# A change to a kernel

A Trainium2 kernel in raw Bass. Each change is traced through the code before it is run; then its result is given, and at the end why.

## The inputs

From the reference program:

~~~python
D_MODEL = 1024
BATCH = 1
SEQ = 2048
DEPTH = 1
CHUNK = 64
WINDOW = 128
WIN_CHUNKS = WINDOW // CHUNK
A_HEADS = 8
A_KV_HEADS = 2
A_HEAD_DIM = 64
A_GROUP = A_HEADS // A_KV_HEADS
A_WIDTH = A_HEADS * A_HEAD_DIM
A_KV_WIDTH = A_KV_HEADS * A_HEAD_DIM
B_HEADS = 4
B_KEY_DIM = 64
B_VAL_DIM = 128
B_QK_WIDTH = B_HEADS * B_KEY_DIM
B_WIDTH = B_HEADS * B_VAL_DIM
B_GATE_RANK = 16
B_GATE_NORM = 16.0
N_BRANCHES = 2
RMS_EPS = 1e-6
NEG_INF = -1e30
SPLIT_SIZES = (A_WIDTH, A_KV_WIDTH, A_KV_WIDTH, A_WIDTH,
               B_QK_WIDTH, B_QK_WIDTH, B_WIDTH, B_WIDTH,
               B_GATE_RANK, N_BRANCHES * D_MODEL)
D_IN = (A_WIDTH + 2 * A_KV_WIDTH + A_WIDTH + 2 * B_QK_WIDTH + 2 * B_WIDTH
        + B_GATE_RANK + N_BRANCHES * D_MODEL)
kernel_name = "hybrid_swa_sink_gla_adaln"
_drawn_inputs = setup_inputs
def setup_inputs(seed: int = 0) -> dict:
    key = jax.random.key(seed)
    ks = jax.random.split(key, 14)
    f32 = jnp.float32
    x = jax.random.normal(ks[0], (BATCH, SEQ, D_MODEL), f32)
    c = jax.random.normal(ks[1], (BATCH, D_MODEL), f32)
    ada_w = jax.random.normal(ks[2], (DEPTH, D_MODEL, 3 * D_MODEL), f32) * (0.5 * D_MODEL ** -0.5)
    ada_b = jax.random.normal(ks[3], (DEPTH, 3 * D_MODEL), f32) * 0.02
    norm_g = 1.0 + 0.02 * jax.random.normal(ks[4], (DEPTH, D_MODEL), f32)
    w_in = jax.random.normal(ks[5], (DEPTH, D_MODEL, D_IN), f32) * (D_MODEL ** -0.5)
    w_alpha = jax.random.normal(ks[6], (DEPTH, B_GATE_RANK, B_QK_WIDTH), f32) * (B_GATE_RANK ** -0.5)
    b_alpha = jax.random.normal(ks[7], (DEPTH, B_QK_WIDTH), f32) * 0.1
    sinks = jax.random.normal(ks[8], (DEPTH, A_HEADS), f32) * 0.5
    head_norm_g = 1.0 + 0.02 * jax.random.normal(ks[9], (DEPTH, B_VAL_DIM), f32)
    w_branch_a = jax.random.normal(ks[10], (DEPTH, A_WIDTH, D_MODEL), f32) * (A_WIDTH ** -0.5)
    w_branch_b = jax.random.normal(ks[11], (DEPTH, B_WIDTH, D_MODEL), f32) * (B_WIDTH ** -0.5)
    w_out = jax.random.normal(ks[12], (DEPTH, D_MODEL, D_MODEL), f32) * (D_MODEL ** -0.5)
    final_norm_g = 1.0 + 0.02 * jax.random.normal(ks[13], (D_MODEL,), f32)
    return {"x": x, "c": c, "ada_w": ada_w, "ada_b": ada_b, "norm_g": norm_g,
            "w_in": w_in, "w_alpha": w_alpha, "b_alpha": b_alpha, "sinks": sinks,
            "head_norm_g": head_norm_g, "w_branch_a": w_branch_a, "w_branch_b": w_branch_b,
            "w_out": w_out, "final_norm_g": final_norm_g}
def setup_inputs(seed=0):
    import zlib
    import numpy as np
    out = dict(_drawn_inputs(seed))
    spreads = {}
    factors = {'ada_b': 5.238,
     'norm_g': 8.0,
     'b_alpha': 8.0,
     'sinks': 8.0,
     'head_norm_g': 29.23,
     'final_norm_g': 7.645}
    for name, (base, spread) in spreads.items():
        noise = np.random.default_rng([zlib.crc32(name.encode()), seed]).standard_normal(out[name].shape)
        drawn = base * np.exp(spread * noise) if base else spread * noise
        out[name] = __import__('jax').numpy.asarray(drawn.astype(out[name].dtype))
    for name, factor in factors.items():
        out[name] = (out[name] * factor).astype(out[name].dtype)
    return out
~~~

## The kernel

This version passes the check below. Parts that the changes do not touch are left out, as marked.

~~~python
import numpy as np
import concourse.bass as bass
from concourse import mybir
P = 128
D = 1024
SEQ = 2048
NT = 512
TILES = SEQ // NT
KB_D = D // P
TB = NT // P
CHUNK = 64
A_HEADS, A_GROUP, A_DIM = 8, 4, 64
# ... lines 13 to 16 left out
MASKED = 1e33
SINK_SCALE = 8.0
RSQRT_MAGIC = 0x5F3759DF
QA, KA, VA, GA, QB, KB, VB, GB, ZA, ZM = 0, 512, 640, 768, 1280, 1536, 1792, 2304, 2816, 2832
PANELS = [
    ("w_in", [(QA, 512)]),
    ("w_in", [(KA, 256), (QB, 256)]),
    ("w_in", [(GA, 512)]),
    ("w_in", [(KB, 256), (ZA, RANK)]),
    ("w_in", [(VB, 512)]),
# ... lines 27 to 36 left out
P_QA, P_KVQ, P_GA, P_KZ, P_VB, P_GB = range(6)
P_ZM = (6, 7, 9, 10)
P_BR = (8, 11)
P_OUT = (12, 13)
SLOTS = 4 * len(PANELS)
DUOS = 4 * len(PANELS)
RING = 7
# ... lines 44 to 49 stand in the diff
          final_g, ada_b_row, ident_in, suffix_in, chunks_in, dist_in, out):
    F32, F32R, I32 = mybir.dt.float32, mybir.dt.float32r, mybir.dt.int32
    ACT, ALU, AX = mybir.ActivationFunctionType, mybir.AluOpType, mybir.AxisListType
    KIB = 1024
    cursor = [(nc.sbuf_base + 63) // 64 * 64]
    def place(name, shape, dt=F32, at=None):
        size = 4 * int(np.prod(shape[1:]))
        offset = cursor[0] if at is None else at
        if at is None:
            cursor[0] += (size + 31) // 32 * 32
        return nc.alloc_sbuf_tensor_at(name, shape, dt, offset=offset)
    def region(kib):
        at = cursor[0]
        cursor[0] += kib * KIB
        return at
    r_h, r_y, r_qv, r_hi, r_lo = region(32), region(32), region(16), region(16), region(16)
    h_hi = place("h_hi", [P, KB_D, NT], F32R, at=r_h)
    h_lo = place("h_lo", [P, KB_D, NT], F32R, at=r_h + 16 * KIB)
# ... lines 68 to 71 left out
    res = place("res", [P, TB, D], at=r_y)
    squares = place("squares", [P, D], at=r_y + 16 * KIB)
# ... lines 74 to 77 left out
    xn = place("xn", [P, TB, D], at=r_qv)
# ... lines 79 to 81 left out
    qbT = place("qbT", [P, 2, NT], at=r_lo)
    kb = place("kb", [P, TB, 256], at=r_lo + 4 * KIB)
    la = place("la", [P, TB, 256], at=r_lo + 8 * KIB)
    lscr = place("lscr", [P, TB, 256], at=r_lo + 12 * KIB)
    m_lo = place("m_lo", [P, KB_D, NT], F32R, at=r_lo)
    ada_ss = [place(f"ada_ss{k}", [P, 2 * D], at=(r_h if k < 4 else r_y) + 8 * KIB * (k % 4)) for k in range(KB_D)]
    ada_gt = [place(f"ada_gt{k}", [P, D], at=r_hi + 4 * KIB * k) for k in range(KB_D)]
    w_split = place("w_split_hi", [P, RING, 2, 512], F32R)
    w_split_lo = place("w_split_lo", [P, RING, 2, 512], F32R)
    stage = [place(f"stage{i}", [P, 2, 512]) for i in range(STAGES)]
    kT = place("kT", [P, CHUNK + NT])
# ... lines 93 to 95 left out
    ident = place("ident", [P, P])
    suffix = place("suffix", [P, P])
    chunks = place("chunks", [P, 2])
    gate_row = place("gate_row", [P, D])
    final_row = place("final_row", [P, D])
# ... lines 101 to 110 stand in the diff
        a = used[0]
        used[0] += n
# ... lines 113 to 119 stand in the diff
    rs_x, rs_o, rs_f = cell(4), cell(16), cell(4)
    rs_m, rs_t = cell(16), cell(16)
# ... lines 122 to 124 left out
    acc = [psum(f"acc{i}", [P, 512]) for i in range(2)]
    ps_s = psum("ps_s", [P, 4, 256])
# ... lines 127 to 137 stand in the diff
        m_plain m_hi_ready m_ready res_ready res_squared result_ready
# ... lines 139 to 150 stand in the diff
     m_plain, m_hi_ready, m_ready, res_ready, res_squared, result_ready,
     dve_step, act_step, pool_step, pe_turn, pool_turn) = (S[n] for n in names)
    CONSTS = 12
    def may_fill(t, f):
        return t * (FILLS // 2) + (f // 2 + 1)
    def filled(t, f):
        return t * FILLS + (f + 1)
    def w_src(panel, duo):
        matrix = PANELS[panel][0]
        if matrix == "w_br":
            return (w_br_a if duo < 2 else w_br_b), 2 * P * (duo % 2)
        return (w_in if matrix == "w_in" else w_out), 2 * P * duo
# ... lines 163 to 196 stand in the diff
                    pool.wait_ge(stage_loaded[s], t * (16 * loads_tile[s]) + 16 * loads_upto[d])
                    pool.wait_ge(w_used, t * DUOS + (d + 1))
                    pool.sem_inc(pool_turn, 1)
                    if d // 4 == P_QA:
                        def split_as(z, k):
                            return z[:, r, k, :].rearrange("p (j g e) -> p j g e", g=2, j=4)
                        parts = [(split_as(w_split, k), split_as(w_split_lo, k),
                                  stage[s][:, k, :].rearrange("p (g j e) -> p j g e", g=2, j=4)) for k in range(2)]
                    else:
                        parts = [(w_split[:, r, :, :n], w_split_lo[:, r, :, :n], stage[s][:, :, :n])]
# ... lines 207 to 209 left out
                    pool.wait_ge(pool_step, t * DUOS + (d + 1))
                    for hi, lo, raw in parts:
                        last = nc.gpsimd.tensor_tensor(lo, raw, hi.bitcast(F32), ALU.subtract)
                    last.then_inc(w_ready, 1)
# ... lines 214 to 246 stand in the diff
                    mm(o, a_hi, b_lo, start=False, stop=False)
                    return first, mm(o, a_lo, b_hi, start=False, stop=stop)
                def weights(panel, k, cols):
                    r = (4 * panel + k // 2) % RING
                    return w_split[:, r, k % 2, cols], w_split_lo[:, r, k % 2, cols]
                def fill(f, panel, ks, first, last_fill, step, ready=None):
                    pe.wait_ge(acc_free[f % 2], may_fill(t, f))
# ... lines 254 to 260 stand in the diff
                        if first and k == 0:
                            product.then_inc(w_used, 1)
# ... lines 263 to 266 left out
                    last.then_inc(acc_full, 1)
                def transposed(panel, f, c0, b, ks, first, last_fill, ready=None):
                    b_hi, b_lo = b
                    def step(k, start, stop):
                        w_hi, w_lo = weights(panel, k, slice(c0, c0 + P))
                        return three(acc[f % 2][:], w_hi, w_lo, b_hi[:, k, :], b_lo[:, k, :], start, stop)
                    fill(f, panel, ks, first, last_fill, step, ready)
                def by_token(panel, f, i, n, a, first, last_fill, ready=None):
                    a_hi, a_lo = a
                    tok = slice(i * P, (i + 1) * P)
                    def step(k, start, stop):
                        w_hi, w_lo = weights(panel, k, slice(0, n))
                        return three(acc[f % 2][:, :n], a_hi[:, k, tok], a_lo[:, k, tok], w_hi, w_lo, start, stop)
                    fill(f, panel, ks_all, first, last_fill, step, ready)
                def evacuated(f):
                    pe.wait_ge(acc_free[f % 2], may_fill(t, f) + 1)
                ks_all = list(range(KB_D))
                h = (h_hi, h_lo)
                def dense(s):
                    panel, b = s // 4, s % 4
                    f = first_fill(s)
                    first, last_fill = b == 0, b == 3
# ... lines 289 to 305 stand in the diff
                        transposed(panel, f, b * P, h, ks_all, first, last_fill)
                    elif panel in P_BR:
# ... lines 308 to 313 left out
                    else:
                        by_token(panel, f, b, 512, (m_hi, m_lo), first, last_fill,
                                 ready=(m_ready, lambda k: k + 1, True) if panel == P_OUT[0] and first else None)
# ... lines 317 to 322 stand in the diff
                    else:
                        pe.wait_ge(scores_read, t * 8 + u)
                    rows = slice(g * A_DIM, (g + 1) * A_DIM)
                    for j in range(A_GROUP):
# ... lines 327 to 334 stand in the diff
                    for half, c0 in ((0, P), (1, 0)):
                        for j in range(A_GROUP):
                            last = nc.tensor.transpose(ps_t[:, half, j * P:(j + 1) * P],
                                                       probs[:, u % 2, j, c0:c0 + P], ident[:])
                    last.then_inc(ptrans_full, 1)
# ... lines 340 to 346 stand in the diff
                    pe.wait_ge(ptrans_dve, t * 8 + (u + 1))
                    vc = slice(g * A_DIM, (g + 1) * A_DIM)
# ... lines 349 to 353 left out
                def y_transpose(n):
# ... lines 355 to 360 left out
                    src = ya if n < 4 else yb
# ... lines 362 to 402 left out
                def read_state(i):
# ... lines 404 to 409 left out
                    pe.sem_inc(pe_turn, 1)
                    for c2 in range(2):
                        tok = slice(i * P + c2 * CHUNK, i * P + (c2 + 1) * CHUNK)
# ... lines 413 to 416 left out
                                      qbT[rows, hp, tok], state[rows, (2 * i + c2) % 4, hp * P:(hp + 1) * P],
                                      start=True, stop=True)
# ... lines 419 to 430 stand in the diff
                        decay_logits()
                    if s == 19:
# ... lines 433 to 435 left out
                        key_values(s - 20)
                    if 21 <= s < 25:
# ... lines 438 to 451 stand in the diff
                if t is None:
                    dve.wait_ge(dve_step, steps[0])
                else:
                    dve.wait_ge(dve_step, t * DVE_TILE + (DVE_BEFORE + steps[0]))
# ... lines 456 to 485 stand in the diff
            V.memset(zaT[:], 1.0)
# ... lines 487 to 512 stand in the diff
            with dve.Fori(0, TILES) as t:
                def freed(f):
                    dve.wait_ge(acc_free[f % 2], may_fill(t, f) + 1)
                def gate(f, b, out_):
                    dve.wait_ge(gate_tanh, t * 8 + (b + 1))
                    V.scalar_tensor_tensor(out_, tmp[:, b % 2, :], 1.0, acc[f % 2][:], ALU.add, ALU.mult
                                           ).then_inc(acc_free[f % 2], 1)
                def bias_and_max(u):
                    pair, g, b = u // 2, u % 2, u % 2
                    dve.wait_ge(scores_full, t * 8 + (u + 1))
                    for j in range(A_GROUP):
                        slope = 2.0 ** -(A_GROUP * g + j + 1)
                        last = V.scalar_tensor_tensor(probs[:, b, j, CHUNK:256], dist[:, 1 if pair else 0, :],
                                                      -SINK_SCALE * slope, ps_s[:, j, 0:WIN], ALU.mult, ALU.add)
                    last.then_inc(scores_read, 1)
                    dve.wait_ge(scores_read, t * 8 + (u + 1))
                    link(V.tensor_reduce(out=maxs[:, u, :], in_=probs[:, b, :, CHUNK:256], op=ALU.max, axis=AX.X), t)
                    link(V.tensor_tensor(maxs[:, u, :], maxs[:, u, :], sink8[:, 4 * g:4 * g + 4], ALU.max), t)
                    V.tensor_tensor(esink[:, u, :], sink8[:, 4 * g:4 * g + 4], maxs[:, u, :], ALU.subtract)
                    V.tensor_scalar(nmax[:, u, :], maxs[:, u, :], -1.0 / SINK_SCALE, None, ALU.mult).then_inc(negmax, 1)
# ... lines 533 to 539 left out
                def scale_and_gate(u):
# ... lines 541 to 544 left out
                    for j in range(A_GROUP):
                        cols = slice((A_GROUP * g + j) * A_DIM, (A_GROUP * g + j + 1) * A_DIM)
# ... lines 547 to 549 left out
                def y_low(n):
                    dve.wait_ge(yT_hi_ready, t * 8 + (n + 1))
                    V.scalar_tensor_tensor(y_lo[:, n, :], ps_t[:, n % 2, :], 0.5 if n < 4 else half_g,
                                           y_hi[:, n, :].bitcast(F32), ALU.mult, ALU.subtract).then_inc(yT_ready, 1)
                def update_state(i):
                    dve.wait_ge(kv_full, t * 4 + (i + 1))
                    for c2 in range(2):
                        ch = 2 * i + c2
                        for hp in range(2):
                            cols = slice(hp * P, (hp + 1) * P)
# ... lines 560 to 562 left out
                                                          ALU.mult, ALU.add)
                        if c2 == 0:
# ... lines 565 to 570 stand in the diff
                        freed(first_fill(4 * P_ZM[2 * q + 1] + 2))
                        freed(first_fill(4 * P_ZM[2 * q + 1] + 3))
                    if n >= 2:
                        dve.wait_ge(m_ready, t * 8 + (n - 1))
                    dve.wait_ge(acc_full, filled(t, f))
                    V.scalar_tensor_tensor(tmp[:, j % 2, :], gate_a[:, j, :], 1.0, acc[f % 2][:], ALU.add, ALU.mult
                                           ).then_inc(acc_free[f % 2], 1)
                    dve.wait_ge(acc_full, filled(t, f + 1))
                    V.scalar_tensor_tensor(tmp2[:, j % 2, :], gate_b[:, j, :], 1.0, acc[(f + 1) % 2][:], ALU.add, ALU.mult
                                           ).then_inc(acc_free[(f + 1) % 2], 1)
                    freed(f)
                    freed(f + 1)
                    V.tensor_tensor(tmp[:, j % 2, :], tmp[:, j % 2, :], tmp2[:, j % 2, :], ALU.add).then_inc(m_plain, 1)
                    dve.wait_ge(m_hi_ready, t * 8 + (n + 1))
                    V.tensor_tensor(m_lo[:, n, :], tmp[:, j % 2, :], m_hi[:, n, :].bitcast(F32), ALU.subtract
                                    ).then_inc(m_ready, 1)
                for s in range(SLOTS):
# ... lines 588 to 590 left out
                    if panel == P_KVQ and b < 2 or panel == P_KZ:
                        dve.wait_ge(acc_full, filled(t, f))
# ... lines 593 to 599 stand in the diff
                    if panel == P_GA:
                        gate(f, b, ya[:, b, :])
# ... lines 602 to 615 stand in the diff
                    if s == 18:
                        dve.wait_ge(log_ready, t + 1)
                        V.scalar_tensor_tensor(la[:], ps_s[:], 0.0, lscr[:], ALU.min, ALU.subtract).then_inc(la_ready, 1)
# ... lines 619 to 621 left out
                    if s == 19:
                        dve.wait_ge(decay_ready, t + 1)
                        V.tensor_tensor(kb[:], kb[:], lscr[:], ALU.mult).then_inc(kb_ready, 1)
# ... lines 625 to 642 left out
                    if 27 <= s < 31:
# ... lines 644 to 653 stand in the diff
                        dve.wait_ge(acc_full, filled(t, f))
# ... lines 655 to 669 stand in the diff
            A = nc.scalar.activation
            steps = [0]
            ACT_BEFORE, ACT_TILE = 3, 5
            def link(ins, t=None):
                ins.then_inc(act_step, 1)
                steps[0] += 1
                if t is None:
                    act.wait_ge(act_step, steps[0])
                else:
                    act.wait_ge(act_step, t * ACT_TILE + (ACT_BEFORE + steps[0]))
            act.sem_inc(stored, 16)
            for dst, src in ((modb, ada_b), (norm_col, norm_g), (half_g, head_g),
# ... lines 682 to 684 left out
                             (final_row[:], final_g.partition_broadcast(P))):
# ... lines 686 to 709 stand in the diff
                for s in range(SLOTS):
# ... lines 711 to 713 left out
                    if panel in (P_QA, P_VB, P_GA, P_GB) + P_ZM or panel == P_KVQ and b >= 2:
                        act.wait_ge(acc_full, filled(t, f))
                    if panel == P_QA:
                        A(qT[:, b, :], a[:], ACT.Copy).then_inc(acc_free[f % 2], 1)
                    if panel == P_KVQ and b >= 2:
                        A(qbT[:, b - 2, :], a[:], ACT.Copy, scale=B_K ** -0.5).then_inc(acc_free[f % 2], 1)
# ... lines 720 to 748 left out
                    if 21 <= s < 25:
# ... lines 750 to 753 left out
                        for hd in range(B_HEADS):
                            hp, low = hd // 2, hd % 2
                            last = A(tmp2[:, 0, hd * B_V:(hd + 1) * B_V],
                                     (ps_o, ps_y)[low][:, hp * B_V:(hp + 1) * B_V], ACT.Square,
                                     accum_out=ssq_o[:, i * 4 + hd:i * 4 + hd + 1])
# ... lines 759 to 764 left out
                    if panel in P_BR:
# ... lines 766 to 776 stand in the diff
                        else:
                            act.wait_ge(res_squared, t * 4 + i)
                        act.wait_ge(res_ready, t * 8 + (5 + i))
                        A(squares[:], res[:, i, :], ACT.Square, accum_out=ssq_f[:, i:i + 1]).then_inc(res_squared, 1)
                assert steps[0] == ACT_TILE, steps
                for i in range(TB):
                    act.wait_ge(result_ready, t * 4 + (i + 1))
                    act.dma_start(out[bass.ds(t * NT + i * P, P), :], res[:, i, :]).then_inc(stored, 16)
def shape_constants():
    r = np.arange(P)
    ident = np.eye(P, dtype=np.float32)
# ... lines 788 to 794 left out
    first = np.where(seen & (key[None, :] >= CHUNK), d, np.float32(MASKED))
# ... lines 796 to 807 left out
    ident, suffix, chunks, dist = shape_constants()
# ... lines 809 to 826 left out
~~~

## The check

Each version is built for the chip and then run in the instruction-level simulator with its race detector on. The run must end, and the outputs must be finite and agree with the reference within bounds. A version can fail by a data race, a semaphore race, a deadlock, NaN or inf, wrong values, a read of memory that it has not written, or a refusal by the build. The simulator fills memory that was never written with NaN and refuses most reads of bytes that still belong to an earlier tile. The race detector takes semaphore waits and drains, with what follows from them, as order. Queue order serves between TensorE's matmuls and transposes, except in the row-tile case below; on another engine it does not order a compute instruction's write after an earlier compute instruction's read, whatever the distance. It also counts as data races, when nothing orders them, two engines on one PSUM bank and 32-partition quadrant, reads included; two matmuls from different row tiles of one tiling mode into one bank and quadrant; and two Pool instructions in which different Q7 cores both read or both write the same 16 partitions, the cores being counted from each operand's start partition. A wait on an engine's compute instruction covers its earlier compute instructions. Most reads of SBUF or PSUM bytes last written under another tensor's name are refused, padding included.

## Change 1, to the kernel above

~~~diff
--- before.py
+++ after.py
@@ -44,6 +44,7 @@
 STAGES = 2
 WIDTH = [sum(n for _, n in cols) for _, cols in PANELS]
 FILLS = SLOTS + 8
+MOD_GROUPS = [(0, D), (D, D + 512), (D + 512, 2 * D)]
 def first_fill(slot):
     return slot + sum(min(max(slot - 4 * p, 0), 4) for p in P_BR)
 def build(nc, x, c, ada_w, ada_b, norm_g, w_in, w_alpha, b_alpha, sinks, head_g, w_br_a, w_br_b, w_out,
@@ -101,10 +102,11 @@
     w_al = place("w_al", [RANK + 1, 256])
     zaT = place("zaT", [RANK + 1, NT])
     za = place("za", [P, TB, RANK])
-    cb = place("cb", [P, KB_D, P], at=cursor[0])
+    ones = place("ones", [P, P], at=r_y)
     tmp = place("tmp", [P, 2, 512])
     tmp2 = place("tmp2", [P, 2, 512])
     small = place("small", [P, 336])
+    h_plain = [tmp2[:, 0, :], tmp2[:, 1, :], tmp[:, 0, :], tmp[:, 1, :]]
     assert cursor[0] <= nc.sbuf_usable_end, cursor[0]
     used = [0]
     def cell(n):
@@ -113,7 +115,7 @@
         return small[:, a:a + n]
     c_col, c_tanh, c_silu = cell(8), cell(8), cell(8)
     shift, gscale, modb, norm_col = cell(8), cell(8), cell(16), cell(8)
-    half_g, sink8 = cell(1), cell(8)
+    half_g, sink8, ones_col = cell(1), cell(8), cell(1)
     maxs, nmax, esink, sums, rden = (cell(32).rearrange("p (u j) -> p u j", j=4) for _ in range(5))
     decay = cell(16)
     ssq_x, ssq_o, ssq_f = cell(4), cell(16), cell(4)
@@ -127,11 +129,13 @@
     ps_t = psum("ps_t", [P, 2, 512])
     ps_y = psum("ps_y", [P, 512])
     ps_o = psum("ps_o", [P, 512])
-    names = """consts_loaded c_loaded ss_loaded gt_loaded x_loaded res_loaded stored
+    first_banks = [ps_t[:, 0, :], ps_t[:, 1, :], ps_s[:, 0:2, :].rearrange("p a n -> p (a n)"),
+                   ps_s[:, 2:4, :].rearrange("p a n -> p (a n)"), ps_y[:], ps_o[:], ps_t[:, 0, :], ps_t[:, 1, :]]
+    names = """consts_loaded c_loaded stored
         w_ready w_used acc_full
-        zeroed c_tanh_done c_ready mod_full mod_ready gate_full gate_ready
-        x_squared x_scaled xT_full xT_plain h_hi_ready h_ready
-        gate_tanh
+        c_tanh_done ss_summed gt_summed mod_full gscale_ready gate_full gate_ready
+        x_squared x_scaled xT_full h_hi_ready h_ready
+        gate_tanh vT_full v_ready
         scores_full scores_read negmax probs_ready ptrans_full ptrans_act ptrans_dve pv_full y_scaled
         zaT_full zaT_ready z_full log_ready la_ready cum_full decay_ready kb_ready kv_full state_ready
         o_full o_squared o_gated yb_ready yT_full yT_hi_ready yT_ready
@@ -139,12 +143,17 @@
         dve_step act_step pool_step pe_turn pool_turn""".split()
     S = {n: nc.alloc_semaphore(n) for n in names}
     acc_free = [nc.alloc_semaphore(f"acc_free{i}") for i in range(2)]
+    xT_read = [nc.alloc_semaphore(f"xT_read{i}") for i in range(2)]
+    x_loaded = [nc.alloc_semaphore(f"x_loaded{i}") for i in range(TB)]
+    res_loaded = [nc.alloc_semaphore(f"res_loaded{i}") for i in range(TB)]
+    ss_loaded = [[nc.alloc_semaphore(f"ss_loaded{n}_{k}") for k in range(KB_D)] for n in range(len(MOD_GROUPS))]
+    gt_loaded = [nc.alloc_semaphore(f"gt_loaded{k}") for k in range(KB_D)]
     stage_loaded = [nc.alloc_semaphore(f"stage_loaded{i}") for i in range(STAGES)]
-    (consts_loaded, c_loaded, ss_loaded, gt_loaded, x_loaded, res_loaded, stored,
+    (consts_loaded, c_loaded, stored,
      w_ready, w_used, acc_full,
-     zeroed, c_tanh_done, c_ready, mod_full, mod_ready, gate_full, gate_ready,
-     x_squared, x_scaled, xT_full, xT_plain, h_hi_ready, h_ready,
-     gate_tanh,
+     c_tanh_done, ss_summed, gt_summed, mod_full, gscale_ready, gate_full, gate_ready,
+     x_squared, x_scaled, xT_full, h_hi_ready, h_ready,
+     gate_tanh, vT_full, v_ready,
      scores_full, scores_read, negmax, probs_ready, ptrans_full, ptrans_act, ptrans_dve, pv_full, y_scaled,
      zaT_full, zaT_ready, z_full, log_ready, la_ready, cum_full, decay_ready, kb_ready, kv_full, state_ready,
      o_full, o_squared, o_gated, yb_ready, yT_full, yT_hi_ready, yT_ready,
@@ -163,34 +172,39 @@
     loads_of = [len(PANELS[d // 4][1]) for d in range(DUOS)]
     loads_upto = [sum(n for e, n in enumerate(loads_of[:d + 1]) if e % STAGES == d % STAGES) for d in range(DUOS)]
     loads_tile = [sum(n for e, n in enumerate(loads_of) if e % STAGES == i) for i in range(STAGES)]
-    def x_tile(t):
-        return x[bass.ds(t * NT, NT), :].rearrange("(i p) d -> p i d", p=P)
+    def x_block(t, i):
+        return x[bass.ds(t * NT + i * P, P), :]
     block = nc.Block()
     with block:
         @block.sync
         def _(sp):
             sp.dma_start(c_col, c).then_inc(c_loaded, 16)
-            for k in range(KB_D):
-                sp.dma_start(ada_ss[k][:], ada_w[k * P:(k + 1) * P, 0:2 * D]).then_inc(ss_loaded, 16)
-            sp.dma_start(xn[:], x[0:NT, :].rearrange("(i p) d -> p i d", p=P)).then_inc(x_loaded, 16)
+            for i in range(TB):
+                sp.dma_start(xn[:, i, :], x[i * P:(i + 1) * P, :]).then_inc(x_loaded[i], 16)
+            def load_duo(d):
+                src, row = w_src(d // 4, d % 4)
+                col = 0
+                for first, n in PANELS[d // 4][1]:
+                    sp.dma_start(stage[d % STAGES][:, :, col:col + n],
+                                 src[row:row + 2 * P, first:first + n].rearrange("(k p) n -> p k n", p=P)
+                                 ).then_inc(stage_loaded[d % STAGES], 16)
+                    col += n
+            for d in range(STAGES):
+                load_duo(d)
+            for n, (m0, m1) in enumerate(MOD_GROUPS):
+                for k in range(KB_D):
+                    sp.dma_start(ada_ss[k][:, m0:m1], ada_w[k * P:(k + 1) * P, m0:m1]).then_inc(ss_loaded[n][k], 16)
             with sp.Fori(0, TILES) as t:
-                for d in range(DUOS):
-                    sp.wait_ge(w_ready, t * DUOS + (d + 1))
-                    src, row = w_src(d // 4, d % 4)
-                    col = 0
-                    for first, n in PANELS[d // 4][1]:
-                        sp.dma_start(stage[d % STAGES][:, :, col:col + n],
-                                     src[row:row + 2 * P, first:first + n].rearrange("(k p) n -> p k n", p=P)
-                                     ).then_inc(stage_loaded[d % STAGES], 16)
-                        col += n
-                sp.wait_ge(m_ready, t * KB_D + KB_D)
-                sp.dma_start(xn[:], x_tile((t + 1) % TILES)).then_inc(x_loaded, 16)
-                sp.dma_start(res[:], x_tile(t)).then_inc(res_loaded, 16)
-            sp.wait_ge(x_loaded, 16 * (TILES + 1))
+                for d in range(STAGES, DUOS + STAGES):
+                    sp.wait_ge(w_ready, t * DUOS + (d - STAGES + 1))
+                    load_duo(d % DUOS)
+            for xl in x_loaded:
+                sp.wait_ge(xl, 16 * (TILES + 1))
+            for i in range(STAGES):
+                sp.wait_ge(stage_loaded[i], TILES * (16 * loads_tile[i]) + 16 * loads_upto[i])
             sp.wait_ge(stored, 16 + 16 * TB * TILES)
         @block.gpsimd
         def _(pool):
-            pool.sem_inc(w_ready, STAGES)
             with pool.Fori(0, TILES) as t:
                 for d in range(DUOS):
                     n, r, s = WIDTH[d // 4], d % RING, d % STAGES
@@ -214,33 +228,24 @@
         @block.tensor
         def _(pe):
             mm = nc.tensor.matmul
-            def x_transpose(T, k):
-                if k == 0:
-                    pe.wait_ge(x_scaled, T + 1)
-                if k >= 2:
-                    pe.wait_ge(xT_plain, T * KB_D + (k - 1))
+            def x_transpose(bank, T, k):
                 for i in range(TB):
-                    last = nc.tensor.transpose(ps_t[:, k % 2, i * P:(i + 1) * P], xn[:, i, k * P:(k + 1) * P], ident[:])
+                    last = nc.tensor.transpose(bank[:, i * P:(i + 1) * P], xn[:, i, k * P:(k + 1) * P], ident[:])
                 last.then_inc(xT_full, 1)
             pe.sem_inc(w_used, RING - 1)
-            pe.wait_ge(c_ready, 1)
-            pe.wait_ge(ss_loaded, 16 * KB_D)
-            for j in range(16):
-                for k in range(KB_D):
-                    last = mm(acc[0][:, j:j + 1], ada_ss[k][:, j * P:(j + 1) * P], c_silu[:, k:k + 1],
-                              start=(k == 0), stop=(k == KB_D - 1))
-            last.then_inc(mod_full, 1)
             pe.wait_ge(consts_loaded, 16 * CONSTS)
-            for k in range(KB_D):
-                x_transpose(0, k)
-            pe.wait_ge(gt_loaded, 16 * KB_D)
-            for half in range(2):
-                if half:
-                    pe.wait_ge(gate_ready, 1)
-                for k in range(KB_D):
-                    last = mm(acc[1][:], cb[:, k, :], ada_gt[k][:, half * 512:half * 512 + 512],
-                              start=(k == 0), stop=(k == KB_D - 1))
-                last.then_inc(gate_full, 1)
+            pe.wait_ge(x_scaled, 1)
+            for k in range(6):
+                x_transpose(first_banks[k], 0, k)
+            for n, (m0, m1) in enumerate(MOD_GROUPS):
+                pe.wait_ge(ss_summed, n + 1)
+                for j in range(m0 // P, m1 // P):
+                    last = mm(acc[n // 2][:, j:j + 1], ada_ss[0][:, j * P:(j + 1) * P], ones_col,
+                              start=True, stop=True)
+                last.then_inc(mod_full, 1)
+            for k in (6, 7):
+                pe.wait_ge(xT_read[k % 2], 1)
+                x_transpose(first_banks[k], 0, k)
             with pe.Fori(0, TILES) as t:
                 def three(o, a_hi, a_lo, b_hi, b_lo, start, stop):
                     first = mm(o, a_hi, b_hi, start=start, stop=False)
@@ -254,7 +259,7 @@
                     for k in ks:
                         duo = 4 * panel + k // 2
                         if first and k % 2 == 0:
-                            pe.wait_ge(w_ready, t * DUOS + (duo + 1 + STAGES))
+                            pe.wait_ge(w_ready, t * DUOS + (duo + 1))
                         if ready is not None and k == ks[0] or ready is not None and ready[2]:
                             pe.wait_ge(ready[0], t * 8 + ready[1](k))
                         product, last = step(k, k == ks[0], k == ks[-1])
@@ -289,17 +294,8 @@
                     if panel == P_QA:
                         transposed(panel, f, b * P, h, ks_all, first, last_fill,
                                    ready=(h_ready, lambda k: k + 1, True) if first else None)
-                    elif panel == P_KVQ and b == 1:
-                        pe.wait_ge(acc_free[f % 2], may_fill(t, f))
-                        for i in range(TB):
-                            tok = slice(i * P, (i + 1) * P)
-                            for k in ks_all:
-                                w_hi, w_lo = weights(panel, k, slice(P, 2 * P))
-                                _, last = three(acc[f % 2][:, tok], h_hi[:, k, tok], h_lo[:, k, tok], w_hi, w_lo,
-                                             k == 0, k == KB_D - 1)
-                        last.then_inc(acc_full, 1)
                     elif panel == P_KVQ:
-                        transposed(panel, f, (0, 0, 256, 384)[b], h, ks_all, first, last_fill)
+                        transposed(panel, f, b * P, h, ks_all, first, last_fill)
                     elif panel in (P_GA, P_KZ, P_VB, P_GB):
                         by_token(panel, f, b, WIDTH[panel], h, first, last_fill)
                     elif panel in P_ZM:
@@ -317,6 +313,7 @@
                 def scores(u):
                     pair, g = u // 2, u % 2
                     if u == 0:
+                        pe.wait_ge(gate_ready, 1)
                         evacuated(2)
                         evacuated(3)
                         evacuated(first_fill(4 * P_KVQ))
@@ -327,8 +324,21 @@
                         last = mm(ps_s[:, j, 0:WIN], qT[rows, j, pair * P:(pair + 1) * P],
                                   kT[rows, pair * P:pair * P + WIN], start=True, stop=True)
                     last.then_inc(scores_full, 1)
+                def adaln_gate():
+                    pe.wait_ge(gt_summed, 1)
+                    for half in range(2):
+                        last = mm(ps_s[:, 2 * half:2 * half + 2, :], ones[:], ada_gt[0][:, half * 512:half * 512 + 512],
+                                  start=True, stop=True)
+                    last.then_inc(gate_full, 1)
+                def v_transpose():
+                    evacuated(first_fill(4 * P_KVQ + 1))
+                    for i in range(TB):
+                        last = nc.tensor.transpose(ps_t[:, 0, i * P:(i + 1) * P], tmp2[:, 0, i * P:(i + 1) * P], ident[:])
+                    last.then_inc(vT_full, 1)
                 def transpose_probs(u):
                     pe.wait_ge(probs_ready, t * 8 + (u + 1))
+                    if u == 0:
+                        pe.wait_ge(v_ready, t + 1)
                     if u:
                         pe.wait_ge(ptrans_act, t * 8 + u)
                         pe.wait_ge(ptrans_dve, t * 8 + u)
@@ -340,7 +350,7 @@
                 def attend(u):
                     pair, g = u // 2, u % 2
                     if u == 0:
-                        evacuated(first_fill(4 * P_KVQ + 1))
+                        pe.wait_ge(v_ready, t + 1)
                     else:
                         pe.wait_ge(y_scaled, t * 8 + u)
                     pe.wait_ge(ptrans_act, t * 8 + (u + 1))
@@ -419,12 +429,17 @@
                     last.then_inc(o_full, 1)
                 for s in range(SLOTS):
                     dense(s)
+                    if 0 <= s - 7 < 8:
+                        scores(s - 7)
                     if 0 <= s - 9 < 8:
                         attend(s - 9)
                     if 0 <= s - 8 < 8:
                         transpose_probs(s - 8)
-                    if 0 <= s - 7 < 8:
-                        scores(s - 7)
+                    if s == 4:
+                        with pe.If(t == 0):
+                            adaln_gate()
+                    if s == 6:
+                        v_transpose()
                     if s == 16:
                         za_transpose()
                     if s == 17:
@@ -438,14 +453,18 @@
                         read_state(s - 21)
                     if 27 <= s < 31:
                         y_transpose(s - 23)
-                    if 52 <= s:
-                        x_transpose(t + 1, 2 * (s - 52))
-                        x_transpose(t + 1, 2 * (s - 52) + 1)
+                    if 51 <= s < 55:
+                        for k in (2 * (s - 51), 2 * (s - 51) + 1):
+                            if k == 0:
+                                pe.wait_ge(x_scaled, (t + 1) + 1)
+                            if k >= 2:
+                                pe.wait_ge(xT_read[k % 2], (t + 1) * 4 + k // 2)
+                            x_transpose(ps_t[:, k % 2, :], t + 1, k)
         @block.vector
         def _(dve):
             V = nc.vector
             steps = [0]
-            DVE_BEFORE, DVE_TILE = 22, 82
+            DVE_BEFORE, DVE_TILE = 46, 86
             def link(ins, t=None):
                 ins.then_inc(dve_step, 1)
                 steps[0] += 1
@@ -456,30 +475,28 @@
             def rsqrt(out_, sq, n, count, t):
                 m, a = rs_m[:, :count], rs_t[:, :count]
                 link(V.tensor_scalar(m, sq, 1.0 / n, EPS, ALU.mult, ALU.add), t)
-                link(V.tensor_scalar(a.bitcast(I32), m.bitcast(I32), 1, None, ALU.logical_shift_right), t)
-                link(V.tensor_scalar(out_.bitcast(I32), a.bitcast(I32), -1.0, float(RSQRT_MAGIC), ALU.mult, ALU.add), t)
+                V.tensor_scalar(out_.bitcast(I32), m.bitcast(I32), -0.5, float(RSQRT_MAGIC), ALU.mult, ALU.add)
+                link(V.tensor_scalar(a, m, -0.5, None, ALU.mult), t)
                 for _ in range(3):
-                    link(V.tensor_tensor(a, out_, out_, ALU.mult), t)
-                    link(V.tensor_tensor(a, a, m, ALU.mult), t)
-                    link(V.tensor_scalar(a, a, -0.5, 1.5, ALU.mult, ALU.add), t)
-                    link(V.tensor_tensor(out_, out_, a, ALU.mult), t)
+                    if count == 1:
+                        link(V.scalar_tensor_tensor(m, out_, a, out_, ALU.mult, ALU.mult), t)
+                    else:
+                        link(V.tensor_tensor(m, out_, out_, ALU.mult), t)
+                        link(V.tensor_tensor(m, m, a, ALU.mult), t)
+                    link(V.scalar_tensor_tensor(out_, m, 1.5, out_, ALU.add, ALU.mult), t)
             def x_scale(T, t):
                 dve.wait_ge(x_squared, T + 1)
                 rsqrt(rs_x, ssq_x, D, TB, t)
                 for i in range(TB):
                     last = V.tensor_scalar(xn[:, i, :], xn[:, i, :], rs_x[:, i:i + 1], None, ALU.mult)
                 last.then_inc(x_scaled, 1)
-            def modulate(T, k):
-                for kk in (k, k + 1):
-                    if kk >= 2:
-                        dve.wait_ge(h_ready, T * KB_D + (kk - 1))
-                    dve.wait_ge(xT_full, T * KB_D + (kk + 1))
-                    V.tensor_scalar(tmp2[:, kk % 2, :], ps_t[:, kk % 2, :], gscale[:, kk:kk + 1], shift[:, kk:kk + 1],
-                                    ALU.mult, ALU.add).then_inc(xT_plain, 1)
-                for kk in (k, k + 1):
-                    dve.wait_ge(h_hi_ready, T * KB_D + (kk + 1))
-                    V.tensor_tensor(h_lo[:, kk, :], tmp2[:, kk % 2, :], h_hi[:, kk, :].bitcast(F32),
-                                    ALU.subtract).then_inc(h_ready, 1)
+            def affine(T, k, bank, buf):
+                dve.wait_ge(xT_full, T * KB_D + (k + 1))
+                V.tensor_scalar(buf, bank, gscale[:, k:k + 1], shift[:, k:k + 1], ALU.mult, ALU.add
+                                ).then_inc(xT_read[0], 1)
+            def h_low(T, k, buf):
+                dve.wait_ge(h_hi_ready, T * KB_D + (k + 1))
+                V.tensor_tensor(h_lo[:, k, :], buf, h_hi[:, k, :].bitcast(F32), ALU.subtract).then_inc(h_ready, 1)
             V.memset(kT[:, 0:CHUNK], 0.0)
             V.memset(v[:, 0, :], 0.0)
             V.memset(state[:, 3, :], 0.0)
@@ -487,26 +504,55 @@
             dve.wait_ge(c_tanh_done, 1)
             link(V.scalar_tensor_tensor(c_silu, c_tanh, 1.0, c_col, ALU.add, ALU.mult))
             link(V.tensor_scalar(c_silu, c_silu, 0.5, None, ALU.mult))
-            for k in range(KB_D):
-                last = V.tensor_copy(cb[:, k, :], c_silu[:, k:k + 1].to_broadcast([P, P]))
-            last.then_inc(c_ready, 1)
+            V.memset(ones_col, 1.0)
+            x_scale(0, None)
+            def weigh(parts, cols, loaded):
+                for k in range(KB_D):
+                    dve.wait_ge(loaded[k], 16)
+                    part, total = parts[k][:, cols], parts[0][:, cols]
+                    if k == 0:
+                        link(V.tensor_scalar(total, part, c_silu[:, 0:1], None, ALU.mult))
+                    elif k < KB_D - 1:
+                        link(V.scalar_tensor_tensor(total, part, c_silu[:, k:k + 1], total, ALU.mult, ALU.add))
+                    else:
+                        last = V.scalar_tensor_tensor(total, part, c_silu[:, k:k + 1], total, ALU.mult, ALU.add)
+                return last
+            for n, (m0, m1) in enumerate(MOD_GROUPS):
+                weigh(ada_ss, slice(m0, m1), ss_loaded[n]).then_inc(ss_summed, 1)
+            def finish_scale(n, k0):
+                four = slice(k0, k0 + 4)
+                link(V.tensor_tensor(gscale[:, four], acc[n][:, 8 + k0:12 + k0], modb[:, 8 + k0:12 + k0], ALU.add))
+                V.scalar_tensor_tensor(gscale[:, four], gscale[:, four], 1.0, norm_col[:, four], ALU.add, ALU.mult
+                                       ).then_inc(gscale_ready, 1)
+                dve.wait_ge(gscale_ready, n + 1)
+                dve.sem_inc(acc_free[n], 1)
             dve.wait_ge(consts_loaded, 16 * CONSTS)
+            dve.wait_ge(mod_full, 2)
+            V.tensor_tensor(shift, acc[0][:, 0:8], modb[:, 0:8], ALU.add)
+            finish_scale(0, 0)
+            affine(0, 0, first_banks[0], h_plain[0])
+            affine(0, 2, first_banks[2], h_plain[2])
+            h_low(0, 0, h_plain[0])
+            h_low(0, 1, h_plain[1])
+            dve.wait_ge(mod_full, 3)
+            finish_scale(1, 4)
+            dve.wait_ge(h_ready, 1)
+            affine(0, 4, first_banks[4], h_plain[0])
+            h_low(0, 2, h_plain[2])
+            h_low(0, 3, h_plain[3])
+            dve.wait_ge(h_ready, 3)
+            affine(0, 6, first_banks[6], h_plain[2])
+            for k in range(4, KB_D):
+                h_low(0, k, h_plain[k % 4])
             link(V.tensor_scalar(sink8, sink8, SINK_SCALE, None, ALU.mult))
             link(V.tensor_scalar(half_g, half_g, 0.5, None, ALU.mult))
-            x_scale(0, None)
-            dve.wait_ge(mod_full, 1)
-            V.tensor_tensor(shift, acc[0][:, 0:8], modb[:, 0:8], ALU.add)
-            link(V.tensor_tensor(gscale, acc[0][:, 8:16], modb[:, 8:16], ALU.add))
-            link(V.scalar_tensor_tensor(gscale, gscale, 1.0, norm_col, ALU.add, ALU.mult))
-            dve.sem_inc(acc_free[0], 1)
-            for k in range(0, KB_D, 2):
-                modulate(0, k)
-            for half in range(2):
-                cols = slice(half * 512, half * 512 + 512)
-                dve.wait_ge(gate_full, half + 1)
-                V.tensor_tensor(gate_row[:, cols], gate_row[:, cols], acc[1][:], ALU.add).then_inc(gate_ready, 1)
-            dve.wait_ge(gate_ready, 2)
-            dve.sem_inc(acc_free[1], 1)
+            dve.wait_ge(ss_summed, 3)
+            V.memset(ones[:], 1.0)
+            weigh(ada_gt, slice(0, D), gt_loaded).then_inc(gt_summed, 1)
+            dve.wait_ge(gate_full, 1)
+            V.tensor_tensor(gate_row[:], gate_row[:], ps_s[:].rearrange("p a n -> p (a n)"), ALU.add
+                            ).then_inc(gate_ready, 1)
+            dve.wait_ge(gate_ready, 1)
             link(V.tensor_scalar(gate_row[:], gate_row[:], 0.5, None, ALU.mult))
             assert steps[0] == DVE_BEFORE, steps
             steps[0] = 0
@@ -565,6 +611,13 @@
                             link(last, t)
                     last.then_inc(state_ready, 1)
                     dve.wait_ge(state_ready, t * 4 + (i + 1))
+                def normalise(blocks):
+                    i0, n = blocks[0], len(blocks)
+                    dve.wait_ge(res_squared, t * 4 + (i0 + n))
+                    rsqrt(rs_f[:, i0:i0 + n], ssq_f[:, i0:i0 + n], D, n, t)
+                    for i in blocks:
+                        V.scalar_tensor_tensor(res[:, i, :], res[:, i, :], rs_f[:, i:i + 1], final_row[:],
+                                               ALU.mult, ALU.mult).then_inc(result_ready, 1)
                 def merge(s, q, j):
                     f, n = first_fill(s), 4 * q + j
                     if j == 0:
@@ -593,7 +646,8 @@
                     if panel == P_KVQ and b == 0:
                         V.tensor_copy(kT[:, CHUNK:], a[:]).then_inc(acc_free[f % 2], 1)
                     if panel == P_KVQ and b == 1:
-                        V.tensor_copy(v[:, 1:, :].rearrange("p i c -> p (i c)"), a[:]).then_inc(acc_free[f % 2], 1)
+                        dve.wait_ge(h_ready, t * 8 + 8)
+                        V.tensor_copy(tmp2[:, 0, :], a[:]).then_inc(acc_free[f % 2], 1)
                     if panel == P_KZ:
                         V.tensor_copy(kb[:, b, :], a[:, 0:256])
                         V.tensor_copy(za[:, b, :], a[:, 256:256 + RANK]).then_inc(acc_free[f % 2], 1)
@@ -602,14 +656,16 @@
                     if panel == P_GB:
                         gate(f, 4 + b, yb[:, b, :])
                     if s == 6:
+                        dve.wait_ge(vT_full, t + 1)
+                        V.tensor_copy(v[:, 1:, :].rearrange("p i c -> p (i c)"), ps_t[:, 0, :]).then_inc(v_ready, 1)
                         dve.wait_ge(stored, t * (16 * TB) + 16)
                         V.memset(probs[:, :, :, 0:CHUNK], 0.0)
+                    if 0 <= s - 7 < 8:
+                        bias_and_max(s - 7)
                     if 0 <= s - 9 < 8:
                         scale_and_gate(s - 9)
                     if 0 <= s - 8 < 8:
                         denominators(s - 8)
-                    if 0 <= s - 7 < 8:
-                        bias_and_max(s - 7)
                     if s == 16:
                         dve.wait_ge(zaT_full, t + 1)
                         V.tensor_copy(zaT[0:RANK, :], ps_t[0:RANK, 0, :]).then_inc(zaT_ready, 1)
@@ -644,10 +700,12 @@
                         y_low(s - 23)
                     if panel in P_BR:
                         merge(s, P_BR.index(panel), b)
+                    if s == 55:
+                        normalise((2,))
                     if panel in P_OUT:
                         cols = slice(P_OUT.index(panel) * 512, P_OUT.index(panel) * 512 + 512)
-                        if s == 4 * P_OUT[0]:
-                            dve.wait_ge(res_loaded, t * 16 + 16)
+                        if panel == P_OUT[0]:
+                            dve.wait_ge(res_loaded[b], t * 16 + 16)
                         n = 4 * P_OUT.index(panel) + b
                         if n >= 2:
                             dve.wait_ge(res_ready, t * 8 + (n - 1))
@@ -655,15 +713,19 @@
                         V.tensor_tensor(tmp[:, b % 2, :], a[:], gate_row[:, cols], ALU.mult).then_inc(acc_free[f % 2], 1)
                         freed(f)
                         V.tensor_tensor(res[:, b, cols], res[:, b, cols], tmp[:, b % 2, :], ALU.add).then_inc(res_ready, 1)
-                    if s == 51:
+                    if s == 50:
                         x_scale(t + 1, t)
-                    if s >= 52:
-                        modulate(t + 1, 2 * (s - 52))
-                dve.wait_ge(res_squared, t * 4 + 4)
-                rsqrt(rs_f, ssq_f, D, TB, t)
-                for i in range(TB):
-                    V.scalar_tensor_tensor(res[:, i, :], res[:, i, :], rs_f[:, i:i + 1], final_row[:], ALU.mult, ALU.mult
-                                           ).then_inc(result_ready, 1)
+                    if 51 <= s < 55:
+                        k = 2 * (s - 51)
+                        if k:
+                            dve.wait_ge(h_ready, (t + 1) * KB_D + (k - 1))
+                        affine(t + 1, k, ps_t[:, 0, :], h_plain[0])
+                        h_low(t + 1, k, h_plain[0])
+                        h_low(t + 1, k + 1, h_plain[1])
+                    if s == 54:
+                        normalise((0, 1))
+                    if s == 55:
+                        normalise((3,))
                 assert steps[0] == DVE_TILE, steps
         @block.scalar
         def _(act):
@@ -686,24 +748,34 @@
                 act.dma_start(dst, src).then_inc(consts_loaded, 16)
             act.dma_start(w_al[0:RANK, :], w_alpha).then_inc(consts_loaded, 16)
             act.dma_start(w_al[RANK:RANK + 1, :], b_alpha).then_inc(consts_loaded, 16)
-            for k in range(KB_D):
-                act.dma_start(ada_gt[k][:], ada_w[k * P:(k + 1) * P, 2 * D:3 * D]).then_inc(gt_loaded, 16)
             act.wait_ge(c_loaded, 16)
             A(c_tanh, c_col, ACT.Tanh, scale=0.5).then_inc(c_tanh_done, 1)
-            def x_square(T, t):
-                act.wait_ge(x_loaded, 16 * T + 16)
-                for i in range(TB):
-                    square = A(squares[:], xn[:, i, :], ACT.Square, accum_out=ssq_x[:, i:i + 1])
-                    if i < TB - 1:
+            def x_square(T, t, blocks=(0, 1, 2, 3)):
+                junk = squares[:] if t is not None else tmp2[:].rearrange("p a n -> p (a n)")
+                for i in blocks:
+                    act.wait_ge(x_loaded[i], 16 * T + 16)
+                    square = A(junk, xn[:, i, :], ACT.Square, accum_out=ssq_x[:, i:i + 1])
+                    if i == 3:
+                        square.then_inc(x_squared, 1)
+                    else:
                         link(square, t)
-                square.then_inc(x_squared, 1)
-            def h_high(T, k):
-                act.wait_ge(xT_plain, T * KB_D + (k + 1))
-                A(h_hi[:, k, :], tmp2[:, k % 2, :], ACT.Copy).then_inc(h_hi_ready, 1)
-            act.wait_ge(mod_full, 1)
+            def affine(T, k, bank, buf):
+                act.wait_ge(xT_full, T * KB_D + (k + 1))
+                A(buf, bank, ACT.Identity, bias=shift[:, k:k + 1], scale=gscale[:, k:k + 1]).then_inc(xT_read[1], 1)
+            def h_high(T, k, buf):
+                act.wait_ge(xT_read[k % 2], T * 4 + (k // 2 + 1))
+                A(h_hi[:, k, :], buf, ACT.Copy).then_inc(h_hi_ready, 1)
             x_square(0, None)
+            act.wait_ge(ss_loaded[-1][KB_D - 3], 16)
             for k in range(KB_D):
-                h_high(0, k)
+                act.dma_start(ada_gt[k][:], ada_w[k * P:(k + 1) * P, 2 * D:3 * D]).then_inc(gt_loaded[k], 16)
+            for k in range(0, KB_D, 2):
+                act.wait_ge(gscale_ready, 1 + (k + 1) // 4)
+                if k >= 4:
+                    act.wait_ge(h_ready, k - 2)
+                affine(0, k + 1, first_banks[k + 1], h_plain[(k + 1) % 4])
+                h_high(0, k, h_plain[k % 4])
+                h_high(0, k + 1, h_plain[(k + 1) % 4])
             assert steps[0] == ACT_BEFORE, steps
             steps[0] = 0
             with act.Fori(0, TILES) as t:
@@ -766,11 +838,29 @@
                         n = 4 * P_BR.index(panel) + b
                         act.wait_ge(m_plain, t * 8 + (n + 1))
                         A(m_hi[:, n, :], tmp[:, b % 2, :], ACT.Copy).then_inc(m_hi_ready, 1)
-                    if s == 50:
-                        x_square(t + 1, t)
+                    if s == 4 * P_BR[1] + 2:
+                        act.wait_ge(m_ready, t * 8 + 6)
+                        for i in (0, 2):
+                            act.dma_start(xn[:, i, :], x_block((t + 1) % TILES, i)).then_inc(x_loaded[i], 16)
+                    if s == 4 * P_BR[1] + 3:
+                        act.wait_ge(m_ready, t * 8 + 8)
+                        act.dma_start(res[:, 0, :], x_block(t, 0)).then_inc(res_loaded[0], 16)
+                        for i in (1, 3):
+                            act.dma_start(xn[:, i, :], x_block((t + 1) % TILES, i)).then_inc(x_loaded[i], 16)
+                        for i in (1, 2, 3):
+                            act.dma_start(res[:, i, :], x_block(t, i)).then_inc(res_loaded[i], 16)
+                    if s == 48:
+                        x_square(t + 1, t, (0, 2))
+                    if s == 49:
+                        x_square(t + 1, t, (1, 3))
+                    if 51 <= s < 55:
+                        k = 2 * (s - 51)
+                        if k:
+                            act.wait_ge(h_ready, (t + 1) * KB_D + k)
+                        affine(t + 1, k + 1, ps_t[:, 1, :], h_plain[1])
+                        h_high(t + 1, k, h_plain[0])
+                        h_high(t + 1, k + 1, h_plain[1])
                     if s >= 52:
-                        h_high(t + 1, 2 * (s - 52))
-                        h_high(t + 1, 2 * (s - 52) + 1)
                         i = s - 52
                         if i == 0:
                             act.wait_ge(x_squared, t + 2)
~~~

### Trace

1. Hunks in order.
- `MOD_GROUPS`: three column groups of the AdaLN projection, 0–1023, 1024–1535 and 1536–2047.
- `cb` goes; `ones` [P,P] goes to r_y; `h_plain` names the halves of tmp2 and tmp; `ones_col` takes one cell of `small`.
- `first_banks`: ps_t, ps_s, ps_y and ps_o banks. New semaphores xT_read[2], x_loaded[4], res_loaded[4], ss_loaded[3][8], gt_loaded[8].
- SP: x blocks, two duos ahead of the loop, then ada_ss by group. Pool drops `sem_inc(w_ready, STAGES)`.
- PE: six early transposes, mod matmuls against ones_col, transposes 6 and 7; w_ready offset; KVQ b=1 transposed; adaln_gate at s=4, v_transpose at s=6; scores before attend; x_transpose from slot 51.
- DVE: shorter rsqrt, affine/h_low, weigh, finish_scale, gate sum, v copy, normalise in parts.
- ACT: x_square per block, affine/h_high, gt loads, xn/res loads, reordered tail.

2. DVE step constants. Before the loop: silu 2, x_scale 1+1+9=11, weigh 3×7=21, finish_scale 2, sink8 and half_g 2, gt weigh 7, gate_row 1. That is 46, equal to `DVE_BEFORE`. Per tile, three old rsqrt calls of 15 become 11+11 plus normalise 11+8+8, so 45 becomes 49, and 82 becomes 86. The assertion holds if the unseen head rsqrt is called once, which the old number fits.

3. w_ready. Do the loads still match? SP preloads d=0 and 1; then for d=2 it waits w_ready ≥ 1, meaning duo 0 is split and stage 0 is free. At d=57 it waits 56 and loads duo 1 of the next tile. PE waits `t*DUOS + (duo + 1)` and Pool no longer pre-increments. The counts agree.

4. adaln_gate deadlock? DVE waits `gate_full` before its loop; PE raises it in slot 4 of t=0. Fills 0–3 are P_QA, evacuated by ACT, and fill 4 needs acc_free[0] ≥ 3: one initial increment plus fills 0 and 2. Fill 4 therefore proceeds without DVE's loop. gt_summed comes from DVE before that wait. No cycle. Each matmul writes 512 fp32, one bank of ps_s.

5. `ones` at r_y lies over ada_ss[4]. Its readers are DVE's weigh steps, and `dve.wait_ge(ss_summed, 3)` precedes the memset. PE reads it after gt_summed, which is later on DVE. Closed. ada_gt[4] shares bytes with qbT; ACT writes qbT at s=6 after acc_full for that slot, which PE raises after its gt_summed wait. Closed by that chain.

6. PSUM of the mod matmuls: groups 0 and 1 go to acc[0] columns 0–11, group 2 to acc[1] columns 12–15. `finish_scale(0, 0)` reads acc[0] 8–11 after mod_full ≥ 2, and `finish_scale(1, 4)` reads acc[1] 12–15 after mod_full ≥ 3. Every column is a single start=True product, so cleared bits do no harm. No bank is shared at the same time.

7. h_plain buffers in the prologue. affine(0,4) rewrites h_plain[0] after h_ready ≥ 1, and h_low(0) itself waited for h_hi_ready 1, so both readers are finished. ACT's affine for 5 rewrites h_plain[1] after h_ready ≥ 2, and for 7 rewrites h_plain[3] after h_ready ≥ 4. Transposes 6 and 7 reuse the ps_t banks after xT_read[k%2] ≥ 1, meaning that k=0 and k=1 have been read. All held.

8. Destination of h_high. `h_hi` is placed `at=r_h`, and ada_ss[0] is at r_h + 0 with 8 KiB, ada_ss[1] at r_h + 8 KiB. h_hi[:, k, :] is 2048 bytes at 2048k:
- k=0: ada_ss[0] columns 0–511.
- k=1: columns 512–1023.
- k=2: columns 1024–1535.
- k=3: bytes 6144–8191, columns 1536–2047.

PE reads ada_ss[0] as stationary operand, group by group. Group 2 reads columns 1536–2047, exactly the bytes of h_hi[:, 3, :]. Is PE's group 2 finished before ACT writes them?

9. ACT waits before `h_high(0, 3, ...)`, in the k=2 trip:
- `act.wait_ge(gscale_ready, 1 + (k + 1) // 4)` is 1 + 3//4 = 1.
- The `if k >= 4` wait is skipped.
- affine(0,3): xT_full ≥ 4, raised by early transposes before any mod matmul.
- h_high(0,2): xT_read[0] ≥ 2, raised by DVE's affine(0,2).
- h_high(0,3): xT_read[1] ≥ 2, ACT's own.

gscale_ready = 1 comes from finish_scale(0,0), which follows `dve.wait_ge(mod_full, 2)`. That covers PE groups 0 and 1 only. affine(0,2) stands before `dve.wait_ge(mod_full, 3)`. So none of ACT's waits reaches mod_full 3.

10. Could the order come the other way round? DVE's weigh of all three groups ends before finish_scale, so DVE's own accesses to ada_ss[0] are ordered. PE's group 2 starts after ss_summed ≥ 3, and its completion is first announced by mod_full 3. DVE's first wait on that stands after h_low(0,1). PE waits for nothing from ACT between group 1 and group 2. Hence ACT's write of h_hi[:, 3, :] and PE's four reads of ada_ss[0][:, 1536:2048] are unordered. The engines are independent processors that synchronise only through semaphores, as the Trainium skill states in its Big Picture page; the distance in time does not help.

11. The neighbours are clean. h_hi 0, 1 and 2 lie over columns that PE finished by mod_full 2. h_hi 4–7 lie over ada_ss[1], read by DVE only. h_lo lies over ada_ss[2] and ada_ss[3], likewise DVE only. The uncovered case is k=3 alone, because gscale is split four by four while its 2 KiB of h_hi falls in the last group.

12. Tile loop, briefly. At s=51 and later, each ps_t[k%2] transpose waits xT_read[k%2] ≥ (t+1)*4 + k//2: four reads per tile for each parity, consistent. ACT's h_ready ≥ (t+1)*8 + k guards h_plain[1]; DVE's k-1 guards h_plain[0]. v_transpose in ps_t bank 0 is followed by transpose_probs, which waits v_ready. Placements of ya, yb, the gates and v are left out.

13. Weighing: constants and space give no refusal (`small` grows by one cell, and `cb` took no space of its own), and the early waits form no cycle. The unordered pair in step 9 exists in the prologue on every run, before any output. On likely timing PE finishes first and values would be right, yet no semaphore orders the pair, and the race detector would be expected to report a data race between ACT's h_hi write and PE's ada_ss0 read.

Verdict before the run: it fails with a data race (chance of passing: 5 in 100).

### Result

The version failed with a data race.

~~~text
RaceCondition: Single-core race (core 0)
WRITE(h_hi_49) without proper synchronization with prior op READ(ada_ss0_70) which is PE instruction #37, but this WRITE is only synchronized with PE instructions through #36.
Prior Instruction I-957 :  PE Matmult wait:S[ss_summed]>=3 out=[dt.float32@acc1_set+12:[[512, 128], [1, 1]]] in=[dt.float32@small_105_set+73:[[336, 128], [1, 1]], dt.float32@ada_ss0_70_set+1536:[[2048, 128], [1, 128]]] start_tensor_calc=True stop_tensor_calc=True tile_size=(128, 128) tile_position=(0, 0) 
Current Instruction I-4242 : ACT Activation wait:S[xT_read1]>=2 out=[dt.float32r@h_hi_49_set+1536:[[4096, 128], [1, 512]]] in=[dt.float32@tmp_103_set+512:[[1024, 128], [1, 512]], 0, 1, 0] func=ActivationFunctionType.Copy  update:S[h_hi_ready]++1
~~~

## Trying a fix

Step 9 found it: prior PE I-957 (`ss_summed` ≥ 3) reads `ada_ss0` at +1536; current ACT I-4242 (`xT_read1` ≥ 2) writes `h_hi` at +1536. #36 ends `mod_full` 2's matmuls, 24 transposes plus 12 products. ACT needs `mod_full` 3 before that write only.

~~~diff
--- before.py
+++ after.py
@@ -776,4 +776,6 @@
                 affine(0, k + 1, first_banks[k + 1], h_plain[(k + 1) % 4])
                 h_high(0, k, h_plain[k % 4])
+                if k == 2:
+                    act.wait_ge(mod_full, 3)
                 h_high(0, k + 1, h_plain[(k + 1) % 4])
             assert steps[0] == ACT_BEFORE, steps
~~~

The third `mod_full` increment is on the last group 2 matmul, so the wait covers all four reads before `h_hi[:, 3, :]` is written. PE reaches it through `ss_summed` 3, which needs nothing from this ACT write, so no cycle appears. No step count or space changes. `h_hi` 0 to 2 lie over finished columns. The remaining risk is a second fault hidden in the tile loop, where several placements are left out. Chance of passing: 85 in 100.

The patched version passed the check.

The run confirms that ACT's missing wait for `mod_full` 3 was the fault; it was not run on a chip. The patch cures it: the write of `h_hi[:, 3, :]` now follows PE's reads. It gives up the overlap of that one write with PE's last group. Asking there for `gscale_ready` 2, which follows `dve.wait_ge(mod_full, 3)` on DVE, would also order it, though at a later point on DVE; that variant was not run.

## Why change 1 failed

Engines synchronise only through semaphores, and unsynchronised access to the same memory is a real hazard: that is the Trainium skill's Big Picture page, applied to the code's placements and waits. Before the change, `act.wait_ge(mod_full, 1)` protected these bytes, since `mod_full` was raised once, after all 16 columns. A chip is therefore exposed too; whether PE ever comes late enough was not run.

The trace in hindsight. Step 9 decided it, on the byte map of step 8, and step 10 named the unordered pair.

Step 12 is too wide in saying that each transpose waits on `xT_read`: in the tile loop that wait stands only under `if k >= 2`, while k = 0 waits for `x_scaled` and k = 1 has no wait of its own.

Step 13's "On likely timing PE finishes first" is a guess, not run. Its "`small` grows by one cell" is not exact: the tile stays `[P, 336]`, and `ones_col` takes one more of its cells. Step 2 leaned on an unseen head `rsqrt`, and step 12 set some left-out placements aside. The failing run settles the race of steps 9 and 10; the patched version passes with the loop waits and step constants of steps 2, 3 and 12 unchanged.

To carry over. When a computation is split into groups so that a later stage starts after an early group, map each early output block by bytes onto the operands of groups still running, and check that the waits before each write, direct or through another engine's waits, cover the last access of those groups to the shared bytes.
